# A change to a kernel

A Trainium2 kernel in Tile. Each change is traced through the code before it is run; then its result is given, and at the end why.

## The inputs

From the reference program:

~~~python
D_MODEL = 1024
BATCH = 1
SEQ = 128
DEPTH = 2
DEC_BATCH = 1
DEC_SEQ = 512
PAST_LEN = 128
GRID_W = 64
HEAD_DIM = 64
HQ_ATTN = D_MODEL // (2 * HEAD_DIM)
KV_ATTN = HQ_ATTN // 4
HQ_SWA = D_MODEL // (2 * HEAD_DIM)
KV_SWA = HQ_SWA // 4
WINDOW = 128
Q_BLOCK = 128
ROPE_THETA = 10000.0
RET_DK = 256
RET_DV = 512
RET_HEADS = D_MODEL // RET_DK
RET_CHUNK = 128
D_FF = 4 * D_MODEL
EPS = 1e-6
NEG_INF = -1e30
ADA_CHUNKS = 6
ATTN_Q_W = HQ_ATTN * HEAD_DIM
ATTN_KV_W = KV_ATTN * HEAD_DIM
SWA_Q_W = HQ_SWA * HEAD_DIM
SWA_KV_W = KV_SWA * HEAD_DIM
ATTN_SPLITS = [ATTN_Q_W, ATTN_Q_W + ATTN_KV_W, ATTN_Q_W + 2 * ATTN_KV_W,
               ATTN_Q_W + 2 * ATTN_KV_W + SWA_Q_W, ATTN_Q_W + 2 * ATTN_KV_W + SWA_Q_W + SWA_KV_W]
ATTN_IN_W = ATTN_Q_W + 2 * ATTN_KV_W + SWA_Q_W + 2 * SWA_KV_W
ATTN_OUT_W = ATTN_Q_W + SWA_Q_W
RET_QK_W = RET_HEADS * RET_DK
RET_V_W = RET_HEADS * RET_DV
RET_SPLITS = [RET_QK_W, 2 * RET_QK_W, 2 * RET_QK_W + RET_V_W]
~~~

The reference program's inputs, by name, type and shape:

~~~text
x_prompt: float32 [1, 128, 1024]
x_sample: float32 [1, 512, 1024]
c: float32 [1, 1024]
cache_l0_attn_k: float32 [1, 128, 2, 64]
cache_l0_attn_v: float32 [1, 128, 2, 64]
cache_l0_swa_k: float32 [1, 128, 2, 64]
cache_l0_swa_v: float32 [1, 128, 2, 64]
state_l1_ret_fwd: float32 [1, 4, 256, 512]
state_l1_ret_bwd: float32 [1, 4, 256, 512]
c_ctx: float32 [1024]
l0_ada_w: float32 [1024, 6144]
l0_ada_b: float32 [6144]
l0_norm_mix: float32 [1024]
l0_norm_mlp: float32 [1024]
l0_w_in: float32 [1024, 1536]
l0_q_norm: float32 [64]
l0_k_norm: float32 [64]
l0_sink: float32 [8]
l0_w_out: float32 [1024, 1024]
l0_mlp_w1: float32 [1024, 4096]
l0_mlp_w2: float32 [4096, 1024]
l1_ada_w: float32 [1024, 6144]
l1_ada_b: float32 [6144]
l1_norm_mix: float32 [1024]
l1_norm_mlp: float32 [1024]
l1_w_in: float32 [1024, 6144]
l1_ret_decay_fwd: float32 [4]
l1_ret_decay_bwd: float32 [4]
l1_ret_gn: float32 [4, 512]
l1_w_out: float32 [2048, 1024]
l1_mlp_w1: float32 [1024, 4096]
l1_mlp_w2: float32 [4096, 1024]
final_norm: float32 [1024]
~~~

## The kernel

This version passes the check below. Parts that the changes do not touch are left out, as marked.

~~~python
from contextlib import ExitStack
import concourse.bass as bass
import concourse.tile as tile
from concourse import mybir
F32 = mybir.dt.float32
F32R = mybir.dt.float32r
ACTF = mybir.ActivationFunctionType
ALU = mybir.AluOpType
AX = mybir.AxisListType
P = 128
NT = 640
HALF = 320
KT = 8
SUB = 1024
# ... lines 15 to 19 left out
    at, n = {}, 0
    for name, w in widths:
        at[name] = (n, n + w)
        n += w
    return at, n
VC, NVEC = columns(("cond", 16), ("nmix0", 16), ("nmlp0", 16), ("nmix1", 16), ("nmlp1", 16), ("nfin", 8),
                   ("adab", 192), ("gn", 16), ("qg", 1), ("kg", 1), ("sink", 8), ("dec", 8), ("pos", 2))
CC, NCON = columns(("ident", 128), ("blk", 128), ("perm", 128), ("cos", 512), ("sin", 512))
MC, NMASK = columns(("prev", 128), ("next", 128))
RC, NRC = columns(("row", 896), ("cosr", 8), ("sinr", 8), ("cosc", 64), ("sinc", 64))
def plan():
# ... lines 31 to 38 stand in the diff
        for u in range(4):
            ada(0, j, u)
    out += [("wout0", r, n) for r in range(2) for n in range(4)]
    def mlp(l):
        m = [("w1", l, n) for n in range(8)]
        for c in range(4):
            if c < 3:
                m.append(("w1", l, 8 * (c + 1)))
                m += [("w2", l, c, n) for n in range(8)]
                m += [("w1", l, 8 * (c + 1) + n) for n in range(1, 8)]
            else:
                m += [("w2o", l, r, n) for r in (6, 7) for n in range(4)]
        return m
    late = [(0, 5, u) for u in range(4)] + [(1, j, u) for j in (1, 0, 2, 4, 3, 5) for u in range(4)]
    m = mlp(0)
    for i in range(0, len(m), 2):
        out += m[i:i + 2]
        if i >= 2 and late:
            ada(*late.pop(0))
    assert not late
    q = [[("wq", h, 0), ("wq", h, 1), ("wk", h, 0), ("wk", h, 1)] for h in range(4)]
    for h in range(4):
# ... lines 61 to 63 left out
        if h < 3:
            out.append(q[h + 1][0])
        out += [("wout1", h, n) for n in range(4)]
    out += mlp(1)
    assert len(out) % 2 == 0
    for i, s in enumerate(out):
        if s[0] == "ada":
            assert i % 2 == s[4]
    return out
PLAN = plan()
# ... lines 74 to 79 left out
class Prog:
    def __init__(self, ctx, tc, ins, outs):
        self.tc, self.nc, self.ins, self.outs = tc, tc.nc, ins, outs
        pool = lambda name, bufs, **k: ctx.enter_context(tc.tile_pool(name=name, bufs=bufs, **k))
        self.const = pool("const", 1)
        self.wraw = pool("wraw", RAWS)
        self.wsp = pool("wsp", SLOTS)
        self.tmp = pool("tmp", 4)
        self.nrm = pool("nrm", 1)
        self.small = pool("small", 4)
        self.raws = {}
        self.dma_at = 16
        self.pos = 16
        self.live = []
        self.first = 0
# ... lines 95 to 100 stand in the diff
            i = self.dma_at
            self.nc.sync.dma_start(
                out=t.rearrange("p (s n) -> p s n", s=2),
                in_=self.ins["w"][i:i + 2].rearrange("s p n -> p s n"),
            )
            self.raws[i // 2] = t
            self.dma_at += 2
    def pump(self, n=1, ada_pe=False):
        nc = self.nc
        while n > 0 and self.pos < len(PLAN):
            i = self.pos
# ... lines 112 to 121 stand in the diff
                r = raw[:, (i % 2) * SUB:(i % 2 + 1) * SUB]
                hi = self.wsp.tile([P, SUB], F32R, tag="wh", name="wh")
                lo = self.wsp.tile([P, SUB], F32R, tag="wl", name="wl")
                nc.scalar.copy(hi, r)
                nc.vector.tensor_tensor(lo, r, hi.bitcast(F32), ALU.subtract)
                self.live.append((what, hi, lo))
                self.held += 1
# ... lines 129 to 134 stand in the diff
            self.pump()
        got, hi, lo = self.live.pop(0)
        assert got == what, (got, what)
# ... lines 138 to 145 stand in the diff
        def turn():
            for i in range(2):
                nc.tensor.transpose(ps[:, 256 + 2 * i:258 + 2 * i], acc[:2, 128 * i:128 * i + 128],
                                    self.ident[:2, :2])
            n = 8 * j + 2 * u
            b = VC["adab"][0] + 2 * (48 * l + n)
            nc.vector.tensor_tensor(
# ... lines 153 to 186 stand in the diff
                nc.tensor.matmul(
                    ps[0:2, 0:256], self.pick[:, 2 * c:2 * c + 2], acc[:, 256 * c:256 * c + 256],
# ... lines 189 to 195 stand in the diff
        return self.ps["pp"].tile([P, 1024], F32, tag="pp", name="pp")
    def modc(self, l, j):
        return self.mod[:, l, 16 * j:16 * j + 16]
    def gain(self, l, j, name):
        a = self.gains[l, j]
        self.nc.vector.scalar_tensor_tensor(a, self.modc(l, j), 1.0, self.vcol(name), ALU.add, ALU.mult)
        return a
    def vcol(self, name):
        return self.vec[:, VC[name][0]:VC[name][1]]
    def acc_new(self):
        return self.nrm.tile([P, HALF], F32, tag="acc", name="acc")
    def sq_acc(self, acc, kt, half):
        nc = self.nc
        x = self.xT[:, kt, HALF * half:HALF * half + HALF]
        if kt == 0:
            nc.scalar.activation(acc, x, ACTF.Square)
# ... lines 212 to 218 stand in the diff
        nc.scalar.activation(out, v, ACTF.Abs_reciprocal_sqrt)
# ... lines 220 to 259 stand in the diff
        for i in n:
            mm(out[i], wh, rh[i], start=start, stop=False)
        for i in n:
            mm(out[i], wh, rl[i], start=False, stop=False)
        for i in n:
            mm(out[i], wl, rh[i], start=False, stop=stop)
    def gemm(self, outs, halves, hi, lo, col, act, kts, ko, start=True, stop=True):
        for j, kt in enumerate(kts):
            c = col(j)
            sl = [slice(HALF * h, HALF * h + HALF) for h in halves]
            self.mm(
                outs, hi[:, c:c + P], lo[:, c:c + P], [act[:, kt, s] for s in sl], [act[:, ko + kt, s] for s in sl],
                start and j == 0, stop and j == len(kts) - 1,
            )
    def gemm_in(self, ps, hi, lo, ha, halves=(0, 1)):
        outs = [ps[:, 512 * h:512 * h + HALF] for h in halves]
        self.gemm(outs, halves, hi, lo, lambda j: P * j, ha, range(KT), KT)
    def both(self, ps):
        return ps.rearrange("p (b n) -> p b n", b=2)[:, :, :HALF]
    def two(self, t):
        return t.rearrange("p (b n) -> p b n", b=2)
    def residual(self, kt, half, ps, g):
        o = HALF * half
        for s, e, c in self.pieces(half):
            k = 2 * kt + c
            x = self.xT[:, kt, s:e]
            self.nc.vector.scalar_tensor_tensor(x, ps[:, s - o:e - o], g[:, k:k + 1], x, ALU.mult, ALU.add)
    def residual_both(self, kt, ps, g):
# ... lines 288 to 295 stand in the diff
                    ws.append(self.take(*name))
                hi, lo = ws[i]
                ps = self.pp()
                for m in range(2):
# ... lines 300 to 325 stand in the diff
        return p, s.close
    def psums(self, name, **tags):
        s = ExitStack()
        return {t: s.enter_context(self.tc.tile_pool(name=name + t, bufs=b, space=bass.MemoryType.PSUM))
# ... lines 330 to 340 stand in the diff
        self.vec = c.tile([P, NVEC], F32, name="vec")
        nc.sync.dma_start(out=self.vec, in_=ins["vec"])
        self.ident = c.tile([P, P], F32, name="ident")
        nc.sync.dma_start(out=self.ident, in_=ins["con"][:, 0:P])
        self.xT = c.tile([P, KT, NT], F32, name="xT")
        self.ones = c.tile([P, P], F32, name="ones")
        nc.vector.memset(self.ones, 1.0 / 1024)
        self.eps = c.tile([P, 1], F32, name="eps")
        nc.vector.memset(self.eps, EPS)
        self.pick = c.tile([P, 4], F32, name="pick")
        nc.vector.memset(self.pick, 0.0)
        nc.vector.memset(self.pick[:, 0:1], 1.0)
        nc.vector.memset(self.pick[:, 3:4], 1.0)
        self.mod = c.tile([P, 2, 96], F32, name="mod")
        self.gains = {(l, j): c.tile([P, 16], F32, name=f"a{l}{j}") for l in range(2) for j in (1, 4)}
# ... lines 356 to 383 stand in the diff
        nc.gpsimd.dma_start(out=self.con, in_=ins["con"][:, P:NCON])
        self.kh = [kv.tile([P, 768], F32R, name=f"kh{i}") for i in range(4)]
# ... lines 386 to 402 stand in the diff
        close_att()
        self.close_ps()
        self.ps, self.close_ps = self.psums("pp1", pp=4)
        hp, self.close_ha = self.scope("ha1", side="left")
        self.ha = hp.tile([P, 16, NT], F32R, name="ha")
        a2, b2 = self.gain(0, 4, "nmlp0"), self.modc(0, 3)
        second = self.last_piece(
            [("wout0", 1, n) for n in range(4)], OView(self.g, 8), range(4), 4, self.modc(0, 2),
            lambda r, half: self.modulate(self.ha, a2, b2, r, half),
        )
        close_kv()
        return second
# ... lines 415 to 417 left out
    def put_k(self, r, g, cols):
        nc = self.nc
        for i in range(2):
            own, other = slice(64 * i, 64 * i + 64), slice(64 - 64 * i, 128 - 64 * i)
            kh, kl = self.kh[2 * g + i], self.kl[2 * g + i]
            nc.scalar.copy(kh[own, cols], r[own])
            nc.scalar.copy(kh[other, cols], r[own])
            nc.vector.tensor_tensor(kl[own, cols], r[own], kh[own, cols].bitcast(F32), ALU.subtract)
            nc.vector.tensor_copy(kl[other, cols], kl[own, cols].bitcast(F32))
    def ctx_kv(self):
        nc = self.nc
        for g in range(2):
            k = self.tmp.tile([P, NT], F32, tag="t", name="kc")
            nc.gpsimd.dma_start(out=k[:, :128], in_=self.ins["kctx"][g])
            nc.gpsimd.dma_start(out=k[:, 128:256], in_=self.ins["vctx"][g])
            self.put_k(k[:, :128], g, slice(640, 768))
            vc = self.two(k[:, 128:256])
            vh = self.v[:, 5, 2 * g:2 * g + 2, 0:64]
            nc.scalar.copy(vh, vc)
            nc.vector.tensor_tensor(self.v[:, 5, 2 * g:2 * g + 2, 64:128], vc, vh.bitcast(F32), ALU.subtract)
    def head_norm(self, ps, gain):
        nc = self.nc
        r = self.tmp.tile([P, NT], F32, tag="t", name="r")
        y = self.tmp.tile([P, NT], F32, tag="t", name="y")
        nc.scalar.activation(self.two(r), self.both(ps), ACTF.Square)
        ms = self.pp()
        for h in range(2):
            nc.tensor.matmul(ms[:, 512 * h:512 * h + HALF], self.cons("blk"), r[:, HALF * h:HALF * h + HALF],
                             start=True, stop=True)
        self.rsqrt(self.two(y), self.both(ms), self.two(r))
        nc.vector.scalar_tensor_tensor(self.two(r), self.both(ps), gain, self.two(y), ALU.mult, ALU.mult)
        return r, y
    def rope(self, r, t):
        nc = self.nc
        sw = self.pp()
        x = r[:, 128:NT]
        nc.tensor.matmul(sw[:, :512], self.cons("perm"), x, start=True, stop=True)
        nc.vector.tensor_tensor(x, x, self.cons("cos"), ALU.mult)
        nc.vector.tensor_tensor(t[:, :512], sw[:, :512], self.cons("sin"), ALU.mult)
        nc.vector.tensor_tensor(x, x, t[:, :512], ALU.add)
    def in_proj0(self, ha):
        nc = self.nc
        pend = None
        for n in (4, 5, 10, 11, 0, 1, 2, 3, 6, 7, 8, 9):
            hi, lo = self.take("win0", n)
            ps = self.pp()
            self.gemm_in(ps, hi, lo, ha)
            if pend is not None:
                self.in_epilogue0(*pend)
            self.done()
            pend = (n, ps)
        self.in_epilogue0(*pend)
    def in_epilogue0(self, n, ps):
        nc = self.nc
        g = int(n >= 6)
        if n in (5, 11):
            r = self.tmp.tile([P, NT], F32, tag="t", name="r")
            nc.scalar.copy(self.two(r), self.both(ps))
            nc.gpsimd.dma_start(out=self.outs["v0"][g], in_=r[:, :128])
            vt = self.pp()
# ... lines 478 to 480 left out
            for i in range(2):
                vh = self.v[:, 0:5, 2 * g + i, 0:64]
                src = s[:, :, 64 * i:64 * i + 64]
                nc.scalar.copy(vh, src)
                nc.vector.tensor_tensor(self.v[:, 0:5, 2 * g + i, 64:128], src, vh.bitcast(F32), ALU.subtract)
            return
        if g == 0:
            r, t = self.head_norm(ps, self.vcol("qg" if n < 4 else "kg"))
        else:
            r = self.tmp.tile([P, NT], F32, tag="t", name="r")
            t = self.tmp.tile([P, NT], F32, tag="t", name="t")
# ... lines 492 to 513 left out
    def spans(self, h, t):
        if h < 8:
            return [(128, 512, 0), (640, 128, 512)]
        b0, b1 = max(t - 1, 0), min(t + 1, 3)
# ... lines 518 to 521 left out
    def qk(self, h, t):
# ... lines 523 to 526 left out
        for k0, n, c in self.spans(h, t):
            ad = []
            if h >= 8 and k0 < 640:
# ... lines 530 to 532 left out
                if t < 3:
                    ad.append((128 * (t + 1 - b0), 128))
            self.scores(s[:, c:c + n], h, q, slice(k0, k0 + n), stop=not ad)
# ... lines 536 to 540 left out
    def t_step(self, h, b, ts, ps):
        pt = self.ps["t"].tile([P, 512], F32, tag="t", name="pt")
        for j, t in enumerate(ts):
            if h < 8:
                c = 128 * b
            else:
                b0, b1 = max(t - 1, 0), min(t + 1, 3)
                c = 128 * (b1 - b0 + 1) if b == 4 else 128 * (b - b0)
            self.nc.tensor.transpose(pt[:, 128 * j:128 * j + 128], ps[t][:, c:c + 128], self.ident)
        return pt[:, :128 * len(ts)]
    def pv_step(self, pv, h, i, b, ts, hi, lo):
        nc = self.nc
        c = slice(128 * ts[0], 128 * ts[-1] + 128)
# ... lines 554 to 556 left out
    def o_step(self, pv, h, o):
        nc = self.nc
        u = self.tmp.tile([P, NT], F32, tag="t", name="u")
        nc.scalar.copy(u[0:64, :512], pv[64:128])
        p0 = 64 * (h % 2)
        nc.vector.tensor_tensor(o[p0:p0 + 64], pv[0:64], u[0:64, :512], ALU.add)
# ... lines 563 to 568 left out
    def timeline(self, fill):
        nc = self.nc
        n = 16
        ps = {h: [] for h in range(n)}
        neg, den, es, turned, pvs = {}, {}, {}, {}, {}
# ... lines 574 to 578 left out
        for tau in range(-6, 5 * n + 2):
            self.tau = tau
            now, before, first = tile_at(tau), tile_at(tau - 1), tile_at(tau - 2)
# ... lines 582 to 589 left out
            if before:
                h, t = before
                p = self.attp.tile([P, NT], F32, tag="p", name="p", bufs=8)
                s = sc.pop(before)
                p = p[:, :s.shape[1]]
                den[before] = self.small.tile([P, 1], F32, tag="den", name="den")
                nc.scalar.activation(p, s, ACTF.Exp, bias=neg[before], scale=0.125, accum_out=den[before])
                if h >= 8:
                    es[before] = self.small.tile([P, 1], F32, tag="es", name="es")
                    b = VC["sink"][0] + h - 8
                    nc.scalar.activation(es[before], neg[before], ACTF.Exp, bias=self.vec[:, b:b + 1])
                ps[h].append(p)
            if cur:
                h, i = cur
                w = 128 * len(ts)
                hi = self.attp.tile([P, 512], F32R, tag="th", name="th", bufs=4)[:, :w]
                lo = self.attp.tile([P, 512], F32R, tag="tl", name="tl", bufs=4)[:, :w]
                nc.scalar.copy(hi, pt)
# ... lines 608 to 611 left out
            if first:
                h, t = first
                if h >= 8:
                    nc.vector.tensor_tensor(den[first], den[first], es.pop(first), ALU.add)
            if now:
                h, t = now
                neg[now] = self.small.tile([P, 1], F32, tag="neg", name="neg")
                if h < 8:
                    nc.vector.tensor_scalar(neg[now], mx, -0.125, None, ALU.mult)
                else:
                    nc.vector.tensor_scalar(neg[now], mx, -0.125, self.nsink[:, h - 8:h - 7], ALU.mult, ALU.min)
# ... lines 623 to 629 stand in the diff
            if last:
                h, i = last
                if i == 0:
                    pvs[h] = self.ps["v"].tile([P, 512], F32, tag="v", name="pv")
                    if h % 2 == 0:
                        o = self.attp.tile([P, 512], F32, tag="o", name="o")
                self.pv_step(pvs[h], h, i, *turned.pop(last))
                if i == 4:
                    self.o_step(pvs.pop(h), h, o)
                    ps[h] = None
            next(fill, None)
    def prompt(self, g):
        nc = self.nc
        mx, neg, den, es = self.smalls("mx", "neg", "den", "es")
        s = self.ps["t"].tile([P, 512], F32, tag="t", name="s")
        p = self.tmp.tile([P, NT], F32, tag="t", name="p")
        q = slice(0, 128)
# ... lines 647 to 650 left out
        nc.vector.tensor_scalar(neg, mx, -0.125, None, ALU.mult)
        if g >= 2:
            nc.vector.tensor_tensor(neg, neg, self.nsink[:, 4 * g - 8:4 * g - 4], ALU.min)
            b = VC["sink"][0] + 4 * g - 8
            nc.vector.tensor_tensor(es, neg, self.vec[:, b:b + 4], ALU.add)
            nc.scalar.activation(es, es, ACTF.Exp)
        for i in range(4):
            c = slice(128 * i, 128 * i + 128)
            nc.scalar.activation(p[:, c], s[:, c], ACTF.Exp, bias=neg[:, i:i + 1], scale=0.125,
                                 accum_out=den[:, i:i + 1])
        yield
        if g >= 2:
            nc.vector.tensor_tensor(den, den, es, ALU.add)
        nc.vector.reciprocal(den, den)
        for i in range(4):
            c = slice(128 * i, 128 * i + 128)
            nc.vector.tensor_scalar(p[:, c], p[:, c], den[:, i:i + 1], None, ALU.mult)
        yield
        pt = self.ps["t"].tile([P, 512], F32, tag="t", name="pt")
        for i in range(4):
            c = slice(128 * i, 128 * i + 128)
            nc.tensor.transpose(pt[:, c], p[:, c], self.ident)
        hi = self.attp.tile([P, 512], F32R, tag="th", name="th", bufs=4)
        lo = self.attp.tile([P, 512], F32R, tag="tl", name="tl", bufs=4)
        self.split(hi, lo, pt)
        yield
# ... lines 677 to 679 left out
        u = self.tmp.tile([P, NT], F32, tag="t", name="u")
        nc.scalar.copy(u[0:64, :512], pv[64:128])
        o = self.tmp.tile([P, NT], F32, tag="t", name="o")
# ... lines 683 to 685 left out
        for e in range(2):
            nc.vector.tensor_tensor(o3[64 * e:64 * e + 64], pv4[0:64, :, e], u4[0:64, :, e], ALU.add)
        yield
        gf = self.g[:, 4 * g:4 * g + 4, 0:128].rearrange("p (f e) n -> p f e n", e=2)
        self.split(gf[:, :, 0], gf[:, :, 1], o3)
        yield
    def attention(self, ap):
        nc, ins = self.nc, self.ins
        self.attp = ap
        self.nsink = ap.tile([P, 8], F32, name="nsink")
        nc.vector.tensor_scalar(self.nsink, self.vcol("sink"), -1.0, None, ALU.mult)
        self.identr = ap.tile([P, P], F32R, name="identr")
        nc.scalar.copy(self.identr, self.ident)
        self.mask = ap.tile([P, NMASK], F32R, name="mask")
        m = self.tmp.tile([P, NT], F32, tag="t", name="m")
        nc.gpsimd.dma_start(out=m[:, :NMASK], in_=ins["mask"])
        nc.scalar.copy(self.mask, m[:, :NMASK])
        self.ps, self.close_ps = self.psums("d", s=2, t=3, v=1)
        self.ada_ps = lambda: self.ps["t"].tile([P, 512], F32, tag="t", name="x")
        def ada(n):
            for _ in range(n):
# ... lines 707 to 716 stand in the diff
            g1 = self.modc(0, 2)
            for n in range(4):
                hi, lo = self.take("wout0", 0, n)
                for m in range(2):
                    for half in range(2):
                        x = self.ps["t"].tile([P, 512], F32, tag="t", name="x")
                        self.gemm([x[:, :HALF]], [half], hi, lo, lambda j: 256 * j + 128 * m,
                                  OView(self.g, 0), range(4), 4)
                        self.residual(2 * n + m, half, x[:, :HALF], g1)
                        if m and half:
                            self.done()
                        yield
        def wait(tau):
            while self.tau < tau:
                yield
        def fills():
            yield from self.prompt(0)
            yield from ada(8)
            yield from self.prompt(1)
            yield from ada(4)
            yield from wait(43)
            yield from out_piece()
            yield from self.prompt(2)
            yield from self.prompt(3)
        fill = fills()
        self.timeline(fill)
        for _ in fill:
            pass
        self.ada_ps = self.pp
    def mlp(self, l, second):
        nc = self.nc
        mp, close = self.scope(f"mlp{l}")
        g = mp.tile([P, 16, NT], F32R, name="g")
        g2 = self.modc(l, 5)
# ... lines 751 to 766 stand in the diff
            for n in range(8):
                ps = self.pp()
# ... lines 769 to 775 stand in the diff
            hi, lo = self.take("w2o", l, 6, n)
            for m in range(2):
                ps = self.pp()
                self.gemm([ps[:, :HALF], ps[:, 512:512 + HALF]], (0, 1), hi, lo, lambda j: 256 * j + 128 * m,
                          g, range(4), KT)
                if m:
                    self.done()
                self.residual_both(2 * n + m, ps, g2)
        if l == 0:
            a, b = self.gain(1, 1, "nmix1"), self.modc(1, 0)
            then = lambda r, half: self.modulate(self.ha, a, b, r, half)
        else:
            then = self.final
        second = self.last_piece([("w2o", l, 7, n) for n in range(4)], g, range(4, 8), KT, g2, then)
        close()
        return second
    def final(self, r, half):
        nc = self.nc
        s = slice(HALF * half, HALF * half + HALF)
        b = VC["nfin"][0]
        for kt in range(KT):
            x = self.xT[:, kt, s]
# ... lines 798 to 803 stand in the diff
        e, z, q = (rp.tile([P, 8], F32, name=n) for n in ("lse", "lsz", "lsq"))
        nc.vector.tensor_scalar(e, t, -1.0, None, ALU.mult)
        nc.vector.tensor_tensor(e, e, t, ALU.min)
        nc.scalar.activation(e, e, ACTF.Exp)
        nc.vector.tensor_scalar(z, e, 2.0, None, ALU.add)
        nc.vector.reciprocal(z, z)
        nc.vector.tensor_tensor(z, z, e, ALU.mult)
        nc.vector.tensor_tensor(q, z, z, ALU.mult)
        nc.vector.memset(e, 1.0 / 21)
        for k in range(19, 0, -2):
            nc.vector.tensor_tensor(e, e, q, ALU.mult)
            nc.vector.tensor_scalar(e, e, 1.0 / k, None, ALU.add)
        nc.vector.tensor_tensor(e, e, z, ALU.mult)
        nc.vector.tensor_scalar(lg, t, 0.0, None, ALU.min)
        nc.vector.scalar_tensor_tensor(lg, e, -2.0, lg, ALU.mult, ALU.add)
    def retention(self, second):
        nc, ins = self.nc, self.ins
        rp, close = self.scope("ret")
        self.rp = rp
        self.rc = rp.tile([P, NRC], F32, name="rc")
        nc.gpsimd.dma_start(out=self.rc, in_=ins["rc"])
        self.qk = rp.tile([P, 8, NT], F32R, name="qk")
        self.rv = rp.tile([P, 5, 2, 512], F32R, name="rv")
        self.at = rp.tile([P, 4, 2, 512], F32R, name="at")
# ... lines 828 to 835 left out
        self.log_sigmoid(self.lg, self.vcol("dec"))
        for d in range(2):
            c = slice(4 * d, 4 * d + 4)
            p = VC["pos"][0] + d
            nc.vector.tensor_scalar(self.wst[:, c], self.lg[:, c], self.vec[:, p:p + 1], None, ALU.mult)
# ... lines 841 to 850 stand in the diff
                self.qk_epilogue(i, ps)
            self.decays(h)
            self.values(h)
            self.new_states(h)
            self.ret_scores()
            self.ret_values(h)
            self.gate(h)
            if h < 3:
                ahead = self.pp()
                self.gemm_in(ahead, *self.take("wq", h + 1, 0), self.ha)
                self.done()
                for n in range(4):
                    hi, lo = self.take("wout1", h, n)
                    for m in range(2):
                        ps = self.pp()
                        self.gemm([ps[:, :HALF], ps[:, 512:512 + HALF]], (0, 1), hi, lo,
                                  lambda j: 256 * j + 128 * m, self.qk, range(4), 4)
                        if m:
                            self.done()
                        self.residual_both(2 * n + m, ps, g1)
                self.qk_epilogue(0, ahead)
        a, b = self.gain(1, 4, "nmlp1"), self.modc(1, 3)
        second = self.last_piece([("wout1", 3, n) for n in range(4)], self.qk, range(4), 4, g1,
                                 lambda r, half: self.modulate(self.ha, a, b, r, half))
        close()
        return second
# ... lines 877 to 879 left out
    def qk_epilogue(self, i, ps):
        nc = self.nc
        r = self.tmp.tile([P, NT], F32, tag="t", name="r")
        sw = self.tmp.tile([P, NT], F32, tag="t", name="sw")
        nc.scalar.copy(self.two(r), self.both(ps))
        nc.scalar.copy(self.two(sw[0:64]), self.both(ps[64:128]))
        nc.scalar.copy(self.two(sw[64:128]), self.both(ps[0:64]))
# ... lines 887 to 895 left out
        nc.vector.tensor_tensor(x, x, cos, ALU.mult)
        nc.vector.tensor_tensor(y, y, sin, ALU.mult)
        nc.vector.tensor_tensor(x, x, y, ALU.add)
        s = i if i < 2 else i + 2
        self.split(self.qk[:, s], self.qk[:, s + 2], r)
    def decays(self, h):
# ... lines 902 to 904 left out
        p = self.vec[:, VC["pos"][0] + 1:VC["pos"][0] + 2]
        for c in (slice(0, 448), slice(448, 896)):
            t = self.toep[:, c]
            a = self.tmp.tile([P, NT], F32, tag="t", name="a")[:, :448]
            nc.vector.tensor_scalar(a, row[:, c], p, 0.0, ALU.subtract, ALU.min)
            nc.vector.tensor_scalar(a, a, lb, -1.0, ALU.mult, ALU.mult)
            nc.vector.tensor_scalar(t, row[:, c], p, 0.0, ALU.subtract, ALU.max)
            nc.vector.scalar_tensor_tensor(t, t, lf, a, ALU.mult, ALU.add)
            nc.scalar.activation(t, t, ACTF.Exp)
        d = self.toep[:, 384:512]
        nc.vector.tensor_tensor(d, d, self.ident, ALU.add)
        nc.scalar.activation(self.decf, row[:, 384:], ACTF.Exp, bias=lf, scale=lf)
        nc.vector.tensor_scalar(self.decb, row[:, 384:], -1.0, 512.0, ALU.mult, ALU.add)
        nc.scalar.activation(self.decb, self.decb, ACTF.Exp, scale=lb)
    def values(self, h):
        nc = self.nc
        ps = [self.pp() for _ in range(3)]
        mm = nc.tensor.matmul
        for s in range(4):
            hi, lo = self.take("wv", h, s)
            for k in range(2):
                kt = 2 * s + k
                c = slice(512 * k, 512 * k + 512)
                for t in range(5):
                    out = ps[t // 2][:, 512 * (t % 2):512 * (t % 2) + 512]
                    q = slice(128 * t, 128 * t + 128)
                    mm(out, self.ha[:, kt, q], hi[:, c], start=kt == 0, stop=False)
                    mm(out, self.ha[:, kt, q], lo[:, c], start=False, stop=False)
                    mm(out, self.ha[:, KT + kt, q], hi[:, c], start=False, stop=kt == KT - 1)
            self.done()
# ... lines 935 to 942 left out
        ps = self.pp()
# ... lines 944 to 983 left out
    def ret_values(self, h):
# ... lines 985 to 989 left out
        for dv in range(4):
# ... lines 991 to 1012 left out
            else:
                sq = self.tmp.tile([P, NT], F32, tag="t", name="sq")
# ... lines 1015 to 1045 left out
def layout(a):
# ... lines 1047 to 1049 left out
    for s in PLAN:
        k = s[0]
        if k == "ada":
            _, l, j, u, half = s
# ... lines 1054 to 1102 left out
    at = np.where(p[:, None] % 64 < 32, t[None] // 64, t[None] % 64).astype(f)
# ... lines 1104 to 1120 left out
    ins = {"w": w, "vec": vec, "con": con, "mask": mask, "rc": rc, "x": x, "kctx": kctx, "vctx": vctx}
    return {k: np.ascontiguousarray(v) for k, v in ins.items()}
OUTS = {"y": (P, KT, NT), "k0": (2, P, P), "v0": (2, P, P), "st": (2, 4, 256, 512)}
def kernel(**inputs):
# ... lines 1125 to 1129 left out
    ins = {k: nc.dram_tensor(f"in_{k}", v.shape, mybir.dt.from_np(v.dtype), kind="ExternalInput").ap()
# ... lines 1131 to 1140 left out
~~~

## The check

Each version is built for the chip and then run in the instruction-level simulator with its race detector on. The run must end, and the outputs must be finite and agree with the reference within bounds. A version can fail by a data race, a semaphore race, a deadlock, NaN or inf, wrong values, a read of memory that it has not written, or a refusal by the build. The simulator fills memory that was never written with NaN and refuses most reads of bytes that still belong to an earlier tile. Tile gives a tile its slot at its first write; tiles of one tag take their slots in the order in which the code first writes them, while other ready work may be reordered; a deadlock over slots is found when the kernel is built. The race detector takes semaphore waits and drains, with what follows from them, as order. Queue order serves between TensorE's matmuls and transposes, except in the row-tile case below; on another engine it does not order a compute instruction's write after an earlier compute instruction's read, whatever the distance. It also counts as data races, when nothing orders them, two engines on one PSUM bank and 32-partition quadrant, reads included; two matmuls from different row tiles of one tiling mode into one bank and quadrant; and two Pool instructions in which different Q7 cores both read or both write the same 16 partitions, the cores being counted from each operand's start partition. A wait on an engine's compute instruction covers its earlier compute instructions. Most reads of SBUF or PSUM bytes last written under another tensor's name are refused, padding included.

## Change 1, to the kernel above

~~~diff
--- before.py
+++ after.py
@@ -31,8 +31,8 @@
     out = []
     def ada(l, j, u):
         out.extend([("ada", l, j, u, 0), ("ada", l, j, u, 1)])
-    for j in (1, 0):
-        for u in range(4):
+    for u in range(4):
+        for j in (1, 0):
             ada(0, j, u)
     out += [("win0", n) for n in (4, 5, 10, 11, 0, 1, 2, 3, 6, 7, 8, 9)]
     for j in (2, 4, 3):
@@ -95,6 +95,7 @@
         self.taken = 0
         self.held = 0
         self.later = []
+        self.quiet = False
     def fill(self):
         while self.dma_at < len(PLAN) and self.dma_at < (self.pos // 2 + RAWS) * 2:
             t = self.wraw.tile([P, 2 * SUB], F32, tag="wr", name="wr")
@@ -112,10 +113,10 @@
             what = PLAN[i]
             raw = self.raws[i // 2]
             if what[0] == "ada":
-                if self.later:
+                if self.later or self.quiet:
                     return
-                (self.ada_pe if ada_pe else self.ada_dve)(raw, *what[1:4])
-                self.pos += 2
+                (self.ada_pe if ada_pe else self.ada_dve)(raw, *what[1:4], self.unit_done)
+                return
             else:
                 if self.held >= SLOTS:
                     return
@@ -129,6 +130,9 @@
                 self.pos += 1
             self.fill()
             n -= 1
+    def unit_done(self):
+        self.pos += 2
+        self.fill()
     def take(self, *what):
         while not self.live:
             self.flush()
@@ -138,8 +142,8 @@
         return hi, lo
     def done(self, n=1):
         self.held -= n
-        self.step()
         self.pump(2)
+        self.step(2)
     def ada_out(self, ps, acc, l, j, u):
         nc = self.nc
         nc.scalar.copy(acc[:2, 0:256], ps[0:2, 0:256])
@@ -153,34 +157,47 @@
                 self.mod[:, l, 2 * n:2 * n + 4], ps[:, 256:260], self.vec[:, b:b + 4], ALU.add
             )
         self.later.append(turn)
-    def step(self):
-        if self.later:
+    def step(self, n=1):
+        while n > 0 and self.later and not self.quiet:
             self.later.pop(0)()
+            n -= 1
     def flush(self):
+        assert not (self.later and self.quiet)
         while self.later:
             self.step()
-    def ada_pe(self, raw, l, j, u):
+    def ada_pe(self, raw, l, j, u, done):
         nc = self.nc
         acc = self.ada_tile.tile([P, 512], F32, tag="ada", name="acc")
         ps = self.ada_ps()
-        for kt in range(KT):
-            nc.tensor.matmul(
-                ps[0:2, 0:256], self.scond[:, 2 * kt:2 * kt + 2], raw[:, 256 * kt:256 * kt + 256],
-                start=kt == 0, stop=kt == KT - 1,
-            )
-        self.ada_out(ps, acc, l, j, u)
-    def ada_dve(self, raw, l, j, u):
+        def some(k):
+            def go():
+                for kt in (k, k + 1):
+                    nc.tensor.matmul(
+                        ps[0:2, 0:256], self.scond[:, 2 * kt:2 * kt + 2], raw[:, 256 * kt:256 * kt + 256],
+                        start=kt == 0, stop=kt == KT - 1,
+                    )
+                if k == 6:
+                    done()
+                    self.ada_out(ps, acc, l, j, u)
+            return go
+        self.later += [some(k) for k in range(0, KT, 2)]
+    def ada_dve(self, raw, l, j, u, done):
         nc = self.nc
         acc = self.ada_tile.tile([P, 512], F32, tag="ada", name="acc")
-        for kt in range(KT):
-            for c in range(2):
-                a = acc[:, 256 * c:256 * c + 256]
-                w = raw[:, 256 * kt:256 * kt + 256]
-                s = self.scond[:, 2 * kt + c:2 * kt + c + 1]
-                if kt == 0:
-                    nc.vector.tensor_scalar(a, w, s, None, ALU.mult)
-                else:
-                    nc.vector.scalar_tensor_tensor(a, w, s, a, ALU.mult, ALU.add)
+        def some(k):
+            def go():
+                for kt in (k, k + 1):
+                    for c in range(2):
+                        a = acc[:, 256 * c:256 * c + 256]
+                        w = raw[:, 256 * kt:256 * kt + 256]
+                        s = self.scond[:, 2 * kt + c:2 * kt + c + 1]
+                        if kt == 0:
+                            nc.vector.tensor_scalar(a, w, s, None, ALU.mult)
+                        else:
+                            nc.vector.scalar_tensor_tensor(a, w, s, a, ALU.mult, ALU.add)
+                if k == 6:
+                    done()
+            return go
         def add():
             ps = self.ada_ps()
             for c in range(2):
@@ -189,7 +206,7 @@
                     start=c == 0, stop=c == 1,
                 )
             self.ada_out(ps, acc, l, j, u)
-        self.later.append(add)
+        self.later += [some(k) for k in range(0, KT, 2)] + [add]
     def ada_ps(self):
         return self.pp()
     def pp(self):
@@ -212,7 +229,7 @@
         else:
             sq = self.tmp.tile([P, NT], F32, tag="t", name="sq")
             nc.scalar.activation(sq[:, :HALF], x, ACTF.Square)
-            nc.vector.tensor_tensor(acc, acc, sq[:, :HALF], ALU.add)
+            nc.gpsimd.tensor_tensor(acc, acc, sq[:, :HALF], ALU.add)
     def rsqrt(self, out, ps, v, scale=1.0):
         nc = self.nc
         nc.scalar.activation(v, ps, ACTF.Identity, bias=self.eps, scale=scale)
@@ -220,40 +237,31 @@
         nc.vector.tensor_tensor(v, v, out, ALU.mult)
         nc.vector.scalar_tensor_tensor(v, v, -0.5, out, ALU.mult, ALU.mult)
         nc.vector.scalar_tensor_tensor(out, v, 1.5, out, ALU.add, ALU.mult)
-    def rstd(self, acc):
-        ps = self.pp()
-        self.nc.tensor.matmul(ps[:, :HALF], self.ones, acc, start=True, stop=True)
+    def rstd(self, acc, ps):
+        self.nc.tensor.matmul(ps, self.ones, acc, start=True, stop=True)
         v = self.tmp.tile([P, NT], F32, tag="t", name="v")
         r = self.nrm.tile([P, HALF], F32, tag="rstd", name="rstd")
-        self.rsqrt(r, ps[:, :HALF], v[:, :HALF])
+        self.rsqrt(r, ps, v[:, :HALF])
         return r
     def pieces(self, half):
         return ((0, 128, 0), (128, HALF, 1)) if half == 0 else ((HALF, NT, 1),)
     def modulate(self, ha, a, b, r, half):
         nc = self.nc
-        o = HALF * half
-        def low(kt, t):
-            for s, e, c in self.pieces(half):
-                k = 2 * kt + c
-                nc.vector.scalar_tensor_tensor(
-                    ha[:, KT + kt, s:e], t[:, s - o:e - o], b[:, k:k + 1], ha[:, kt, s:e].bitcast(F32),
-                    ALU.add, ALU.subtract,
-                )
+        s = slice(HALF * half, HALF * half + HALF)
         last = None
-        for kt in range(KT):
-            t = self.tmp.tile([P, NT], F32, tag="t", name="t")
-            for s, e, c in self.pieces(half):
-                k = 2 * kt + c
-                nc.vector.scalar_tensor_tensor(
-                    t[:, s - o:e - o], self.xT[:, kt, s:e], a[:, k:k + 1], r[:, s - o:e - o], ALU.mult, ALU.mult
-                )
-            for s, e, c in self.pieces(half):
-                k = 2 * kt + c
-                nc.scalar.activation(ha[:, kt, s:e], t[:, s - o:e - o], ACTF.Identity, bias=b[:, k:k + 1])
+        for kt in range(KT + 1):
+            if kt < KT:
+                t = self.tmp.tile([P, NT], F32, tag="t", name="t")[:, :HALF]
+                nc.vector.tensor_tensor(t, self.xT[:, kt, s], r, ALU.mult)
+                for p, e, c in self.pieces(half):
+                    k = 2 * kt + c
+                    u = t[:, p - s.start:e - s.start]
+                    nc.scalar.activation(u, u, ACTF.Identity, bias=b[:, k:k + 1], scale=a[:, k:k + 1])
+                nc.scalar.copy(ha[:, kt, s], t)
             if last is not None:
-                low(kt - 1, last)
+                nc.vector.tensor_tensor(ha[:, KT + kt - 1, s], last, ha[:, kt - 1, s].bitcast(F32), ALU.subtract)
             last = t
-        low(KT - 1, last)
+            yield
     def mm(self, out, wh, wl, rh, rl, start, stop):
         mm = self.nc.tensor.matmul
         n = range(len(out))
@@ -288,8 +296,10 @@
         for h in range(2):
             self.residual(kt, h, ps[:, 512 * h:512 * h + HALF], g)
     def last_piece(self, names, act, kts, ko, g, modulate):
+        self.flush()
+        self.quiet = True
         ws = []
-        acc = None
+        acc = mod = None
         for half in range(2):
             for i, name in enumerate(names):
                 if half == 0:
@@ -300,26 +310,32 @@
                     self.gemm([ps[:, 512 * m:512 * m + HALF]], [half], hi, lo,
                               lambda j: 256 * j + 128 * m, act, kts, ko)
                 if half == 1:
+                    if i == 0:
+                        mod = modulate(self.rstd(acc, self.pp()[:, :HALF]), 0)
                     self.done()
-                    if i == 0:
-                        modulate(self.rstd(acc), 0)
+                    for _ in range(2 if i < 3 else 9):
+                        next(mod, None)
                 if i == 0:
                     acc = self.acc_new()
                 for m in range(2):
                     self.residual(2 * i + m, half, ps[:, 512 * m:512 * m + HALF], g)
                     self.sq_acc(acc, 2 * i + m, half)
-        return lambda: modulate(self.rstd(acc), 1)
+        self.quiet = False
+        return lambda room: modulate(self.rstd(acc, room), 1)
     def first_group(self, names, ha, second, epilogue):
+        self.quiet = True
         w = [self.take(*n) for n in names]
         ps = [self.pp() for _ in names]
         for i in range(len(names)):
             self.gemm_in(ps[i], *w[i], ha, (0,))
             if i == 0:
-                second()
+                for _ in second(ps[-1][:, 512:512 + HALF]):
+                    pass
         for i in range(len(names)):
             self.gemm_in(ps[i], *w[i], ha, (1,))
             self.done()
             epilogue(i, ps[i])
+        self.quiet = False
     def scope(self, name, side="right", bufs=1):
         s = ExitStack()
         p = s.enter_context(self.tc.tile_pool(name=name, bufs=bufs, side=side))
@@ -330,11 +346,11 @@
                 for t, b in tags.items()}, s.close
     def run(self):
         with self.tc.manual_schedule():
-            self.boot()
-            second = self.layer0()
+            second = self.layer0(self.boot())
             second = self.mlp(0, second)
             second = self.retention(second)
-            self.mlp(1, second)()
+            for _ in self.mlp(1, second)(self.pp()[:, :HALF]):
+                pass
     def boot(self):
         nc, ins = self.nc, self.ins
         c = self.const
@@ -356,28 +372,72 @@
         self.scond = c.tile([P, 16], F32, name="scond")
         nc.scalar.activation(self.scond, self.vcol("cond"), ACTF.Silu)
         self.ps, self.close_ps = self.psums("pp0", pp=4)
-        bp, close = self.scope("boot")
-        self.ada_tile, close_tiles = self.scope("adab", bufs=4)
+        hp, self.close_ha = self.scope("ha0", side="left")
+        ha = hp.tile([P, 16, NT], F32R, name="ha")
+        bp, close = self.scope("boot", bufs=5)
+        self.ada_tile = bp
+        xn = bp.tile([P, KT, NT], F32, name="xn", bufs=1)
         raw = []
-        for i in range(8):
-            t = bp.tile([P, 2 * SUB], F32, name=f"b{i}")
+        for k in range(0, KT, 4):
+            nc.sync.dma_start(out=self.xT[:, k:k + 4, :], in_=ins["x"][:, k:k + 4, :])
+        def load(i):
+            t = bp.tile([P, 2 * SUB], F32, name="raw")
             nc.sync.dma_start(out=t.rearrange("p (s n) -> p s n", s=2),
                               in_=ins["w"][2 * i:2 * i + 2].rearrange("s p n -> p s n"))
             raw.append(t)
-            if i in (1, 3):
-                k = 4 * (i // 2)
-                nc.sync.dma_start(out=self.xT[:, k:k + 4, :], in_=ins["x"][:, k:k + 4, :])
-        self.fill()
+        for i in range(5):
+            load(i)
+        acc, r = (bp.tile([P, NT], F32, name=k, bufs=1) for k in ("acc", "r"))
+        for kt in range(KT):
+            sq = acc
+            if kt:
+                sq = self.tmp.tile([P, NT], F32, tag="t", name="sq")
+            nc.scalar.activation(sq, self.xT[:, kt], ACTF.Square)
+            if kt:
+                nc.vector.tensor_tensor(acc, acc, sq, ALU.add)
+        nop = lambda: None
+        a1, b1 = self.gains[0, 1], self.modc(0, 0)
+        g1 = self.vcol("nmix0")
+        last = None
+        def low(kt, t):
+            nc.vector.tensor_tensor(ha[:, KT + kt], t, ha[:, kt].bitcast(F32), ALU.subtract)
         for i in range(8):
-            (self.ada_dve if i % 2 else self.ada_pe)(raw[i], *PLAN[2 * i][1:4])
-            if i % 2:
-                self.step()
-                self.step()
-        self.flush()
-        close_tiles()
+            self.ada_pe(raw[i], *PLAN[2 * i][1:4], nop)
+            if i % 2 == 0:
+                self.step(4)
+                if i + 5 < 8:
+                    load(i + 5)
+                continue
+            self.flush()
+            if i + 5 < 8:
+                load(i + 5)
+            if i == 3:
+                self.fill()
+            if i == 1:
+                ps = self.pp()
+                for h in range(2):
+                    nc.tensor.matmul(ps[:, 512 * h:512 * h + HALF], self.ones, acc[:, HALF * h:HALF * h + HALF],
+                                     start=True, stop=True)
+                v = self.tmp.tile([P, NT], F32, tag="t", name="v")
+                self.rsqrt(self.two(r), self.both(ps), self.two(v))
+                for kt in range(KT):
+                    nc.vector.tensor_tensor(xn[:, kt], self.xT[:, kt], r, ALU.mult)
+            for kt in (i - 1, i):
+                c = slice(2 * kt, 2 * kt + 2)
+                nc.vector.scalar_tensor_tensor(a1[:, c], self.modc(0, 1)[:, c], 1.0, g1[:, c], ALU.add, ALU.mult)
+                t = xn[:, kt]
+                for p, e, k in ((0, 128, 2 * kt), (128, NT, 2 * kt + 1)):
+                    nc.scalar.activation(t[:, p:e], t[:, p:e], ACTF.Identity, bias=b1[:, k:k + 1],
+                                         scale=a1[:, k:k + 1])
+                nc.scalar.copy(ha[:, kt], t)
+                if last:
+                    low(*last)
+                last = (kt, t)
+        low(*last)
         close()
         self.ada_tile = self.nrm
-    def layer0(self):
+        return ha
+    def layer0(self, ha):
         nc, ins = self.nc, self.ins
         kv, close_kv = self.scope("kv")
         self.con = kv.tile([P, NCON - P], F32, name="con")
@@ -386,17 +446,9 @@
         self.kl = [kv.tile([P, 768], F32R, name=f"kl{i}") for i in range(4)]
         self.v = kv.tile([P, 6, 4, 128], F32R, name="v")
         self.g = kv.tile([P, 16, NT], F32R, name="gq")
-        a1, b1 = self.gain(0, 1, "nmix0"), self.modc(0, 0)
-        hp, close_ha = self.scope("ha0", side="left")
-        ha = hp.tile([P, 16, NT], F32R, name="ha")
-        for half in range(2):
-            acc = self.acc_new()
-            for kt in range(KT):
-                self.sq_acc(acc, kt, half)
-            self.modulate(ha, a1, b1, self.rstd(acc), half)
         self.ctx_kv()
         self.in_proj0(ha)
-        close_ha()
+        self.close_ha()
         self.close_ps()
         ap, close_att = self.scope("att", side="left")
         self.attention(ap)
@@ -623,7 +675,10 @@
             if first:
                 h, t = first
                 nc.vector.reciprocal(den[first], den[first])
-                nc.gpsimd.tensor_scalar(ps[h][t], ps[h][t], den.pop(first), None, ALU.mult)
+                if t % 2:
+                    nc.scalar.mul(ps[h][t], ps[h][t], den.pop(first))
+                else:
+                    nc.vector.tensor_scalar(ps[h][t], ps[h][t], den.pop(first), None, ALU.mult)
             if cur:
                 nc.vector.tensor_tensor(lo, pt, hi.bitcast(F32), ALU.subtract)
             last = divmod(tau - 1, 5) if 0 <= tau - 1 < 5 * n else None
@@ -707,10 +762,9 @@
                 if PLAN[self.pos][0] != "ada":
                     return
                 self.pump(1, ada_pe=True)
-                yield
-                yield
-                self.step()
-                yield
+                while self.later:
+                    self.step()
+                    yield
         def out_piece():
             self.flush()
             self.pump(SLOTS)
@@ -751,16 +805,17 @@
         def hidden(n, ps):
             r = mp.tile([P, NT], F32, tag="r", name="r", bufs=2)
             s = mp.tile([P, NT], F32, tag="s", name="s", bufs=2)
+            self.step(1)
             nc.scalar.activation(self.two(r), self.both(ps), ACTF.Relu)
-            nc.vector.tensor_tensor(s, r, r, ALU.mult)
+            nc.scalar.activation(s, r, ACTF.Square)
             self.split(g[:, n], g[:, KT + n], s)
         def w1(n):
             ps = self.pp()
             self.gemm_in(ps, *self.take("w1", l, n), self.ha)
             self.done()
             return ps
-        self.first_group([("w1", l, n) for n in range(3)], self.ha, second, hidden)
-        for n in range(3, 8):
+        self.first_group([("w1", l, n) for n in range(4)], self.ha, second, hidden)
+        for n in range(4, 8):
             hidden(n, w1(n))
         for c in range(3):
             ahead = w1(8 * (c + 1))
@@ -769,7 +824,9 @@
                 self.gemm_in(ps, *self.take("w2", l, c, n), g)
                 self.done()
                 self.residual_both(n, ps, g2)
+                self.step(1)
             hidden(0, ahead)
+            self.step(2)
             for n in range(1, 8):
                 hidden(n, w1(8 * (c + 1) + n))
         for n in range(4):
@@ -798,6 +855,7 @@
             nc.vector.scalar_tensor_tensor(x, x, self.vec[:, b + kt:b + kt + 1], r, ALU.mult, ALU.mult)
             if kt % 2:
                 nc.sync.dma_start(out=self.outs["y"][:, kt - 1:kt + 1, s], in_=self.xT[:, kt - 1:kt + 1, s])
+            yield
     def log_sigmoid(self, lg, t):
         nc = self.nc
         rp = self.rp
@@ -841,10 +899,10 @@
         nc.scalar.activation(self.wst, self.wst, ACTF.Exp)
         nc.vector.tensor_scalar(self.wst, self.wst, 0.0625, None, ALU.mult)
         g1 = self.modc(1, 2)
-        names = [("wq", 0, 0), ("wq", 0, 1), ("wk", 0, 0)]
+        names = [("wq", 0, 0), ("wq", 0, 1), ("wk", 0, 0), ("wk", 0, 1)]
         self.first_group(names, self.ha, second, self.qk_epilogue)
         for h in range(4):
-            for i in range(3 if h == 0 else 1, 4):
+            for i in range(1, 4) if h else ():
                 ps = self.pp()
                 self.gemm_in(ps, *self.take("wq" if i < 2 else "wk", h, i % 2), self.ha)
                 self.done()
~~~

### Trace

1. Hunks in order.
- `plan`: the boot units become u-major, j in (1, 0).
- `quiet` is added. `pump` hands `unit_done` to the ada functions and returns. `done` pumps, then calls `step(2)`.
- `ada_pe` and `ada_dve` split into closures of two kt each in `later`; tags "ada", pp or t.
- `sq_acc` adds on Pool.
- `rstd` takes its PSUM from outside. `modulate` becomes a generator over tmp "t".
- `last_piece` sets quiet and interleaves `mod`. `first_group` lends `ps[-1][:, 512:832]`.
- `boot` computes ha, with bp at bufs=5 and xn, acc, r. `layer0` loses that code.
- `timeline` moves its scaling from Pool to ACT or DVE. The ada fill yields per step.
- `hidden` squares on ACT, with extra steps. First groups have 4 names. `final` yields.

2. Boot columns. The units are i=0 (0,1,0), i=1 (0,0,0), i=2 (0,1,1), i=3 (0,0,1). `turn` writes mod columns 2n to 2n+4 with n = 8j+2u, so after i=1 columns 16:20 and 0:4 exist. kt 0 and 1 read `modc(0, 1)[:, 0:4]` and b1 columns 0 to 3, which are exactly those. i=3 serves kt 2, 3, and i=7 (u=3) serves kt 6, 7. Is the turn issued by then? At i=0, `step(4)` runs four `some` and leaves [turn]; at i=1 four more are appended and `flush` drains all, both turns included. `layout` walks `PLAN`, so the weights follow the new order.

3. Boot raw slots: `name="raw"`, 5 slots. `load(5)` follows `step(4)` at i=0, by which time all eight reads of raw 0 are issued. `load(6)` follows the flush at i=1, `load(7)` follows `step(4)` at i=2. No sixth live tile arises. The ada accumulators carry tag "ada", apart from boot's "acc".

4. Boot space per partition: ha 40960, raw 40960, xn 20480, acc and r 5120, ada 5×2048 = 10240; sum 117760. Layer 0 already held kv 82944 (con 5120, kh and kl 24576, v 12288, gq 40960) plus ha 40960 = 123904. Boot stays 6144 below that known-good peak. ha0 on the left survives `close()` of bp on the right, and `self.close_ha()` runs before "ha1" replaces the handle.

5. Boot arithmetic. acc is first written by ACT at kt 0, then added to. The two ones-matmuls fill 0:320 and 512:832, which `both(ps)` reads. xn = x·r, then Identity with scale a and bias b on 0:128 and 128:640, as `pieces` splits it. `low(*last)` after the loop covers kt 7, so all 16 planes of ha are written.

6. `modulate`: trips kt 0 to 8. At kt=0 it makes t and no low part. At kt=4 it makes t4 and low plane KT+3. At kt=8 only KT+7. For half 1, `p - s.start` is 0 and the slice is 0:320. In `last_piece` the `next` calls number 2+2+2+9 = 15, against nine yields plus the end, so every plane is issued; `final` needs eight. Does a suspended tile starve tag "t" (4 slots)? It holds one t, two sq follow, then the next t: distance three, and the low part frees the first. The rstd r (one slot) is finished before `second` writes the next.

7. `acc` has one slot. At half 1, i=0, the ones-matmul on the old acc is issued before `acc_new`. The Pool add has F32 SBUF operands on partitions 0 to 127, so each Q7 core keeps its own sixteen; the cross-core hazard the Trainium skill describes in its GPSIMD Engine Reference does not arise, and Tile supplies the semaphores against ACT and TensorE.

8. `first_group` takes four pp tiles, two banks each, all eight banks. A fifth tile would wait for ever. `second` writes the second bank of `ps[3]`, and the rsqrt reads it before `gemm_in(ps[3], ..., (1,))` restarts that bank. `gemm_in(ps[3], ..., (0,))` writes the other bank, and the Trainium skill's PSUM page limits a `first_mm` clear to its own 2 KiB bank. `hidden` calls `step`, but quiet stops it. The printed lines of `qk_epilogue` take only tmp tiles; lines 887 to 895 are left out.

9. Can `take` spin or assert while quiet? It spins if live is empty and PLAN[pos] is ada. After wout0 come w1 0 to 3, and only then ada(0,5,0): the first group needs nothing beyond. In mlp(0), 64 entries give 31 eligible pairs for 28 units; the last ada follows w2o 6,1. Taking w2o 6,3 passes it before `last_piece`. Later plans have no ada. `flush` precedes quiet, and nothing pumps between `quiet = False` and the next `first_group`, so the assertion holds.

10. Does a `turn` outlive its PSUM pool? In in_proj0 a DVE unit is five closures plus turn, six steps, taken by `step(2)` in the same `done` that starts it. Thus (some, some), (some, some), (add, turn): add and turn always fall together. A leftover [some, some, add] or [add] asks `self.ada_ps()` only when run, so it gets a t tile in attention. The same parity holds in `out_piece`; any rest is flushed after `ada_ps` is back to `pp`.

11. Raw reuse in the deferred units: `done()` runs after the k=6 reads, and only then does pos rise and `fill` write a new tile. Until then PLAN[pos] is ada and `later` bars a second start.

12. Is mod complete when used late? `residual_both(0)` reads the columns of (0,5,0). Taking w2 0,0 passes units u0 to u2, and u2 could not start before u1's turn. n=4, 5 need u2, complete because u3 began; n=6 needs u3, complete because ada(1,1,0) was passed. gain(0,4) comes after the j=3 units began, gain(1,1) after many later ones.

13. PSUM in mlp with single steps: `ahead`, the current ps and one ada tile make three of four. In attention the ada tile holds one of three t slots for longer, beside one pt consumed in the same tau. The fill is longer, about 60 yields before `out_piece`, but `wait(43)` only sets a minimum and `for _ in fill` drains the rest.

14. `nc.scalar.mul(ps[h][t], ps[h][t], den)` uses a [P,1] F32 operand; the Trainium skill's ScalarE page permits a per-partition pointer scale, though the builder form with an AP is not printed. The reciprocal precedes it, and Tile waits across engines. `hidden` squares r after Relu into s, both legal on ACT.

15. Weighing: no fault was met. The riskiest new access is the rstd written into the second bank of the fourth pp tile while all banks are taken; it is closed by `second(ps[-1][:, 512:512 + HALF])` being drained before the `(1,)` loop, with quiet barring other pp tiles. Left-out lines of `qk_epilogue` and the AP form of `scalar.mul` leave a small doubt. The forecast is a pass.

Verdict before the run: it passes the check (chance of passing: 85 in 100).

### Result

The version passed the check.

## Why change 1 passed

A near version deadlocked:

~~~text
DeadlockException: Deadlock detected!
Tile pp_4387 (needed by I-4388, InstMatmult from kernel.py::202) is waiting for a slot of tag 'pp' (without tag= or offset=, a tile's tag is its name) of pool 'pp1pp' (bufs=4); all of that tag's slots are held by pp_4203, pp_4204, pp_4205, pp_4206.
Tile wr_4427 (needed by I-4428, InstDMACopy from kernel.py::102) is waiting for a slot of tag 'wr' (without tag= or offset=, a tile's tag is its name) of pool 'wraw' (bufs=2); all of that tag's slots are held by wr_4166, wr_4383.
If the tiles on a line above must be live at the same time, raise bufs= for their tag or give some of them another tag.
  line 1184, in kernel: with tile.TileContext(nc) as tc:
~~~

From that version to this one:

~~~diff
--- before.py
+++ after.py
@@ -96,4 +96,5 @@
         self.held = 0
         self.later = []
+        self.quiet = False
     def fill(self):
         while self.dma_at < len(PLAN) and self.dma_at < (self.pos // 2 + RAWS) * 2:
@@ -113,5 +114,5 @@
             raw = self.raws[i // 2]
             if what[0] == "ada":
-                if self.later:
+                if self.later or self.quiet:
                     return
                 (self.ada_pe if ada_pe else self.ada_dve)(raw, *what[1:4], self.unit_done)
@@ -158,8 +159,9 @@
         self.later.append(turn)
     def step(self, n=1):
-        while n > 0 and self.later:
+        while n > 0 and self.later and not self.quiet:
             self.later.pop(0)()
             n -= 1
     def flush(self):
+        assert not (self.later and self.quiet)
         while self.later:
             self.step()
@@ -295,4 +297,6 @@
             self.residual(kt, h, ps[:, 512 * h:512 * h + HALF], g)
     def last_piece(self, names, act, kts, ko, g, modulate):
+        self.flush()
+        self.quiet = True
         ws = []
         acc = mod = None
@@ -317,6 +321,8 @@
                     self.residual(2 * i + m, half, ps[:, 512 * m:512 * m + HALF], g)
                     self.sq_acc(acc, 2 * i + m, half)
+        self.quiet = False
         return lambda room: modulate(self.rstd(acc, room), 1)
     def first_group(self, names, ha, second, epilogue):
+        self.quiet = True
         w = [self.take(*n) for n in names]
         ps = [self.pp() for _ in names]
@@ -330,4 +336,5 @@
             self.done()
             epilogue(i, ps[i])
+        self.quiet = False
     def scope(self, name, side="right", bufs=1):
         s = ExitStack()
~~~

`first_group` is the tight place. `ps = [self.pp() for _ in names]` now takes four tiles from a pool with `pp=4`. At its second loop `self.done()` runs before `epilogue(i, ps[i])`, the call that reads `ps[0]` and frees its slot. In `hidden`, the epilogue of `mlp`, `self.step(1)` also stands before the Relu that reads the tile. Any fifth pp tile asked for at that `done()` or at that first `step(1)` waits for a release that is issued only later.

The near version did this. The deferred `add` closure calls `self.ada_ps()`, which is `self.pp()`. Its matmul fits the message: pp_4387 is needed by an InstMatmult, while four consecutively numbered tiles, pp_4203 to pp_4206, hold every slot. wr_4383 comes just before pp_4387, as when the k = 6 closure calls `done()` and `fill`. If 4384 is that tile's DMA, 4385 and 4386 fit the tiles `r` and `s` of `hidden`, so `add` likely ran at the `self.step(1)` that follows them. The wait of wr_4427 is likely a consequence. The call was likely in `mlp(0)`, where ada units remain in the plan.

Here `if self.later or self.quiet: return` starts no unit, `while n > 0 and self.later and not self.quiet` runs none, and `self.flush()` at the head of `last_piece` leaves none pending. The rule, no more live tiles of a tag than `bufs`, comes from the message. The PLAN puts w1 0 to 3 before ada(0,5,0), so `take` does not spin under quiet.

On a chip. No chip run of this version is shown, and a pass in the simulator leaves that open.

The trace in hindsight. The forecast was right, and step 8 decided it: four tiles fill the pool, "A fifth tile would wait for ever", and quiet bars it. The near version's message confirms that sentence. Step 9 closes the opposite danger; its 64 entries, 31 pairs and 28 units recount correctly, as do step 4's 117760 and 123904 bytes.

Step 13's "about 60 yields before `out_piece`" is about right: 12 units of 5 give 60 at most for ada, units begun in `in_proj0` lower that to 52, and two prompts add five yields each. Nothing rests on it.

The pass settles the checker side of two doubts: the pointer form of `nc.scalar.mul`, and the left-out lines of `qk_epilogue`.

To carry over. When deferred work can allocate from a pool that another routine fills completely, check every hook called before that routine's first release. Check too that a flag barring the hooks cannot leave a take loop waiting on a barred plan entry.
